# A change to a kernel

A Trainium2 kernel in raw Bass. Each change is traced through the code before it is run; then its result is given, and at the end why.

## The inputs

From the reference program:

~~~python
D_MODEL = 1024
BATCH = 1
SEQ = 512
DEPTH = 2
N_MIXERS = 2
HEAD_DIM = 128
N_MAIN_HEADS = 12
N_MEM_HEADS = 4
N_MEM = 256
INNER = (N_MAIN_HEADS + N_MEM_HEADS) * HEAD_DIM
MAIN_W = N_MAIN_HEADS * HEAD_DIM
MEM_W = N_MEM_HEADS * HEAD_DIM
RET_KEY_DIM = HEAD_DIM // 2
BLOCK_Q = 128
RET_CHUNK = 128
ROPE_BASE = 10000.0
EPS = 1e-6
NEG = -1e30
FOX_IN = 3 * MAIN_W + N_MAIN_HEADS + MEM_W + INNER
RET_IN = 2 * N_MAIN_HEADS * RET_KEY_DIM + MAIN_W + MEM_W + INNER
N_FOX = len(range(0, DEPTH, N_MIXERS))
N_RET = len(range(1, DEPTH, N_MIXERS))
DEPTH_2 = 1
DILATED_PATTERNS = ((128, 1), (512, 4), (2048, 16))
N_GROUPS = len(DILATED_PATTERNS)
HEADS_PER_GROUP = 4
N_HEADS_A = N_GROUPS * HEADS_PER_GROUP
QKV_WIDTH = N_HEADS_A * HEAD_DIM
ATTN_OUT = HEADS_PER_GROUP * HEAD_DIM
CONV_DIM = D_MODEL
CONV_WIDTH = 31
D_FF = 2816
FFN_CONV_WIDTH = 3
N_BUCKETS = 32
MAX_DISTANCE = 2048
IN_WIDTH = 3 * QKV_WIDTH + 2 * CONV_DIM + 2 * D_MODEL
RMS_EPS = 1e-6
LN_EPS = 1e-5
def setup_inputs(seed=0):
    out = dict(first_inputs(seed))
    for name, value in second_inputs(seed + 1).items():
        if name != "x":
            out[name + "_2"] = value
    return out
def setup_inputs(seed=0):
    import zlib
    import numpy as np
    out = dict(_drawn_inputs(seed))
    spreads = {}
    factors = {'mem_norm_g': 8.0, 'b_gate_2': 8.0, 'conv_ln_b_2': 3.381, 'ffn_conv_b_2': 3.38}
    for name, (base, spread) in spreads.items():
        noise = np.random.default_rng([zlib.crc32(name.encode()), seed]).standard_normal(out[name].shape)
        drawn = base * np.exp(spread * noise) if base else spread * noise
        out[name] = __import__('jax').numpy.asarray(drawn.astype(out[name].dtype))
    for name, factor in factors.items():
        out[name] = (out[name] * factor).astype(out[name].dtype)
    return out
~~~

## The kernel

This version passes the check below. Parts that the changes do not touch are left out, as marked.

~~~python
from contextlib import ExitStack
from typing import NamedTuple
import concourse.bass as bass
import numpy as np
from concourse import mybir
F32 = mybir.dt.float32
F32R = mybir.dt.float32r
BF16 = mybir.dt.bfloat16
ALU = mybir.AluOpType
ACT = mybir.ActivationFunctionType
AX = mybir.AxisListType.X
P = 128
S = 512
D = 1024
KC = D // P
# ... lines 16 to 33 left out
FFC = 3
D_FF = 2816
FC = D_FF // P
# ... lines 37 to 46 left out
RING = 4
HI_AHEAD, LO_AHEAD = 3, 2
class Phase(NamedTuple):
# ... lines 50 to 53 left out
    def n(self, i, b):
        return i * self.nb + (self.B + b)
    def place(self, par, b):
        return par * self.nb + self.B + b
    def slot(self, par, b):
        return self.place(par, b) % RING
    def g(self, i, k):
        return i * self.ng + (self.G + k)
    def bank(self, k):
        return (self.G + k) % 2
# ... lines 64 to 77 left out
V_MPRE, V_MPOST, V_FPRE, V_FPOST, V_ROWS = 72, 80, 88, 96, 104
V_FINALPRE, V_HALFGATE, V_COLS = 104, 112, 128
def build(nc, t, out):
    PH, TOTAL = phases()
    order = list(PH)
    ctx = ExitStack()
    with ctx:
# ... lines 85 to 88 left out
        def sem(name):
            return ctx.enter_context(nc.semaphore(name))
        X = sb("X", [P, KC, S])
        Hh = sb("Hh", [P, KC, S], F32R)
        Hl = sb("Hl", [P, KC, S], F32R)
        whi = [sb(f"whi{s}", [P, KC, P], F32R) for s in range(RING)]
        with ExitStack() as landing:
            wraw = [sb(f"wraw{s}", [P, KC, P], F32, landing) for s in range(RING)]
        wlo = [sb(f"wlo{s}", [P, KC, P], F32R) for s in range(RING)]
        ident = sb("ident", [P, P])
        mean_d = sb("mean_d", [P, P])
        vec = sb("vec", [P, V_COLS])
        dwT = sb("dwT", [P, KC * CONV + 8])
        ffT = sb("ffT", [P, 4 * 2 * FC])
        rms = sb("rms", [P, S])
        acc = sb("acc", [P, S])
        sq = sb("sq", [P, S])
        sq2 = sb("sq2", [P, S])
# ... lines 107 to 146 left out
        with ExitStack() as two:
# ... lines 148 to 169 left out
            with ExitStack() as mix:
                Gh = sb("Gh", [P, KC, S], F32R, mix)
                Gl = sb("Gl", [P, KC, S], F32R, mix)
                ya = sb("ya", [P, S], F32, mix)
                mixed = sb("mixed", [P, S], F32, mix)
        with ExitStack() as three:
            Y = sb("Y", [P, KC, S], F32, three)
# ... lines 177 to 183 left out
        proj = [pb(f"proj{i}") for i in range(2)]
        A = [pb(f"A{i}") for i in range(4)]
        PV = pb("PV")
        VT = pb("VT")
# ... lines 188 to 209 left out
        w_landed = [sem(f"w_landed{s}") for s in range(RING)]
        w_hi = sem("w_hi")
        w_lo = sem("w_lo")
        w_used = sem("w_used")
        evac = sem("evac")
        in_x, in_mem, in_vec, in_const = sem("in_x"), sem("in_mem"), sem("in_vec"), sem("in_const")
        in_rope, in_bucket, in_c, in_btab = sem("in_rope"), sem("in_bucket"), sem("in_c"), sem("in_btab")
        in_decay = [sem(f"in_decay{e}") for e in range(2)]
        act_turn, sp_turn, dve_turn = sem("act_turn"), sem("sp_turn"), sem("dve_turn")
        c_stored, b_stored, c_masked = sem("c_stored"), sem("b_stored"), sem("c_masked")
        dve_own, act_own = sem("dve_own"), sem("act_own")
        rb_set = sem("rb_set")
        turned0 = sem("turned0")
        taken0 = sem("taken0")
        mem_sq, mem_rms, mem_scaled, mem_turned, mem_hi, mem_lo = (sem(x) for x in ("mem_sq", "mem_rms", "mem_scaled", "mem_turned", "mem_hi", "mem_lo"))
        b_made, b_out, o_last = sem("b_made"), sem("b_out"), sem("o_last")
        h_hi, h_ready = sem("h_hi"), sem("h_ready")
        sq_ready, sq2_ready, acc_done = sem("sq_ready"), sem("sq2_ready"), sem("acc_done")
        stats, rms_ready, sq2_scaled = sem("stats"), sem("rms_ready"), sem("sq2_scaled")
        f_step, f_act, c_ready = sem("f_step"), sem("f_act"), sem("c_ready")
        scores, maxed, exped, normed = sem("scores"), sem("maxed"), sem("exped"), sem("normed")
        turned, probs_out, pv_done, o_done = sem("turned"), sem("probs_out"), sem("pv_done"), sem("o_done")
        v_turned, v_out, z_tanh, gated = sem("v_turned"), sem("v_out"), sem("z_tanh"), sem("gated")
        r_scores, r_decayed, r_pv, r_ob, r_ms, r_rms, r_out = (sem(x) for x in ("r_scores", "r_decayed", "r_pv", "r_ob", "r_ms", "r_rms", "r_out"))
        r_half = sem("r_half")
        r_vturned, r_v, r_swap, r_roped, r_tanh, r_table = (sem(x) for x in ("r_vturned", "r_v", "r_swap", "r_roped", "r_tanh", "r_table"))
        g_tanh, g_in, g_conv = sem("g_tanh"), sem("g_in"), sem("g_conv")
        l_mean, l_centred, l_sq, l_var, l_rms, l_normed, l_tanh, l_gated, l_hi, l_lo = (sem(x) for x in (
            "l_mean", "l_centred", "l_sq", "l_var", "l_rms", "l_normed", "l_tanh", "l_gated", "l_hi", "l_lo"))
        d_scores, d_maxed, d_normed, d_turned, d_out, d_pv = (sem(x) for x in ("d_scores", "d_maxed", "d_normed", "d_turned", "d_out", "d_pv"))
        d_exped, d_stored, d_came, d_diff, d_weights, d_factor = (sem(x) for x in ("d_exped", "d_stored", "d_came", "d_diff", "d_weights", "d_factor"))
        d_vturned, d_v, d_hi, d_lo = sem("d_vturned"), sem("d_v"), sem("d_hi"), sem("d_lo")
        m_tanh, m_mixed, m_hi, m_lo = sem("m_tanh"), sem("m_mixed"), sem("m_hi"), sem("m_lo")
        u_conv0, u_tanh, u_f, u_hi, u_lo = (sem(x) for x in ("u_conv0", "u_tanh", "u_f", "u_hi", "u_lo"))
# ... lines 244 to 249 stand in the diff
            if not isinstance(value, int) or value > 0:
                eng.wait_ge(s, value)
        def apart(eng, counter):
            eng.sem_inc(counter, 1)
        class Own:
            def __init__(self, eng, s):
                self.eng, self.s, self.base, self.k = eng, s, 0, 0
            def mark(self, ins):
                ins.then_inc(self.s, 1)
                self.k += 1
            def settle(self):
                self.eng.wait_ge(self.s, self.base + self.k)
            def turns(self, first, last, per, i):
                self.start = self.base + self.k
                self.base, self.k, self.per = self.start + (i - first) * per, 0, per
                self.end = self.start + (last - first) * per
# ... lines 266 to 318 left out
        PART = ((0, 4 * P), (4 * P, 3 * P), (7 * P, 4 * P), (11 * P, 4 * P))
# ... lines 320 to 324 left out
        def ret_place(e, j):
            bank, at = ((A[e], 0), (A[2 + e], 0), (PV, 2 * P * e), (A[2 + e], 3 * P))[j]
# ... lines 327 to 330 left out
        def _(sp):
# ... lines 332 to 341 left out
            for half in range(2):
                at = slice(half * S, (half + 1) * S)
                sp.dma_start(xin[:, :, at], rows_by(t["x"][0], "(a p) n -> p a n")[:, :, at]).then_inc((in_x, in_x_late)[half], 16)
# ... lines 345 to 392 left out
        def _(pool):
            def split(name, i, b, par=0):
                ph = PH[name]
                n, s = ph.n(i, b) + LO_AHEAD, (ph.place(par, b) + LO_AHEAD) % RING
                if isinstance(n, int) and n >= TOTAL:
                    return
                r = rows_of(name, i, b, LO_AHEAD)
                pool.wait_ge(w_hi, n + 1)
                pool.tensor_tensor(wlo[s][:, 0:r, :], wraw[s][:, 0:r, :], whi[s][:, 0:r, :].bitcast(F32), ALU.subtract).then_inc(w_lo, 1)
            pool.memset(rb[:], 1.0).then_inc(rb_set, 1)
            for n in range(LO_AHEAD):
                pool.wait_ge(w_hi, n + 1)
                pool.tensor_tensor(wlo[n][:], wraw[n][:], whi[n][:].bitcast(F32), ALU.subtract).then_inc(w_lo, 1)
            split("forget", 0, 0)
            def fox_turn(i):
# ... lines 408 to 425 left out
                if isinstance(i, int) and i == 0:
                    pool.wait_ge(in_mask, 16)
                pool.tensor_tensor(cdiag[:].rearrange("p (a b) -> p a b", a=NT), cbias[:].rearrange("p (a b) -> p a b", a=NT),
                                   maskf.unsqueeze(1).broadcast_to([P, NT, P]), ALU.add).then_inc(c_masked, 1)
            def ret_turn(i, par):
                for e in range(2):
                    since(pool, r_decayed, 2 * i + (e - 1))
                    src = t["c_decay"][2 * i + e] if isinstance(i, int) else t["c_decay"][bass.ds(2 * i + e, 1)].rearrange("a p n -> (a p) n")
                    pool.dma_start(decay[e][:], src).then_inc(in_decay[e], 16)
                for b in range(6):
                    split("ret", i, b, par)
            def turns(name):
                pars = pairs(name)
                with pool.Fori(0, TURNS[name] // pars) as h:
# ... lines 440 to 443 left out
            with pool.Fori(1, HEADS) as i:
                fox_turn(i)
            turns("mem0")
            turns("wo0")
            pool.wait_ge(maxed, HEADS)
            ret_turn(0, 0)
            ret_turn(1, 1)
            with pool.Fori(1, HEADS // 4) as h:
                for par in range(2):
                    ret_turn(h * 2 + par, par)
            for name in ("mem1", "wo1", "glu"):
                turns(name)
            pool.wait_ge(b_stored, 16)
            pool.wait_ge(rms_ready, 4)
            for g in range(GROUPS):
# ... lines 459 to 466 stand in the diff
        @block.scalar
        def _(act):
            own = Own(act, act_own)
            f = act.activation
            def split(name, i, b, par=0):
                ph = PH[name]
                n, n0 = ph.n(i, b) + HI_AHEAD, ph.place(par, b) + HI_AHEAD
                if isinstance(n, int) and n >= TOTAL:
                    return
                s = n0 % RING
                act.wait_ge(w_landed[s], landed(ph, i, n0, par))
                r = rows_of(name, i, b, HI_AHEAD)
                since(act, w_used, n - (RING - 1))
                f(whi[s][:, 0:r, :], wraw[s][:, 0:r, :], ACT.Copy).then_inc(w_hi, 1)
# ... lines 481 to 484 left out
            def rms_of(src, dst, k, ready=stats):
                act.wait_ge(ready, k)
                own.mark(f(src[:], src[:], ACT.Ln, bias=EPS))
                own.settle()
                f(dst[:], src[:], ACT.Exp, scale=-0.5).then_inc(rms_ready, 1)
            def first_hi(n):
                act.wait_ge(w_landed[n], 16)
                f(whi[n][:], wraw[n][:], ACT.Copy).then_inc(w_hi, 1)
            def first_h(c):
                act.wait_ge(x_done, c + 1)
                f(Hh[:, c, :], X[:, c, :], ACT.Identity, scale=vec[:, V_NORM + c:V_NORM + c + 1]).then_inc(h_hi, 1)
# ... lines 496 to 504 left out
            for c in range(X_DVE, KC):
                act.wait_ge(turned0, 2 + c)
                f(X[:, c, :], x_bank[c][:], ACT.Copy).then_inc(x_done, 1)
# ... lines 508 to 511 left out
            for i in range(NT):
                if i:
                    act.wait_ge(x_squared, i)
                f(memsq[:], xin[:, i, :], ACT.Square, accum_out=x_sums[:, i:i + 1]).then_inc(x_squared, 1)
# ... lines 516 to 518 left out
            f(x_roots, x_logs, ACT.Exp, scale=-0.5).then_inc(x_rooted, 1)
            split("fox", 0, 0)
            act.wait_ge(in_mem, 16)
            for a in range(MT):
                if a:
                    act.wait_ge(mem_sq, a)
                f(memsq[:], memin[:, a, :], ACT.Square, accum_out=small[:, 20 + a:21 + a]).then_inc(mem_sq, 1)
# ... lines 526 to 528 left out
            f(small[:, 24:26], small[:, 22:24], ACT.Exp, scale=-0.5).then_inc(mem_rms, 1)
# ... lines 530 to 534 left out
            def mem_high(c):
                act.wait_ge(mem_turned, c + 1)
                f(Mh[:, c, :], A[c % 4][:, 0:NMEM], ACT.Identity, scale=vec[:, V_MEM + c:V_MEM + c + 1]).then_inc(mem_hi, 1)
# ... lines 538 to 552 left out
            def z_and_v(name, i, u):
                act.wait_ge(evac, PH[name].g(i, 3) + 1)
                f(ztanh[:], z[0][:], ACT.Tanh, scale=0.5).then_inc(z_tanh, 1)
                act.wait_ge(v_turned, u + 1)
                w = S if name == "fox" else NMEM
                f(vtok[0][:].rearrange("p a b -> p (a b)")[:, 0:w], VT[:, 0:w], ACT.Copy).then_inc(v_out, 1)
# ... lines 559 to 578 left out
            def ret_square(r, e):
                act.wait_ge(r_pv, r + 1)
                since(act, r_ms, r - 1)
                f(osq[e][:], ret_sum[e][:], ACT.Square).then_inc(r_ob, 1)
            def ret_rms(r, e):
# ... lines 584 to 588 left out
                f(A[2 + e][:], A[2 + e][:], ACT.Exp, scale=-0.5).then_inc(r_rms, 1)
            def ret_tanh(i, e):
                act.wait_ge(evac, PH["ret"].g(i, 4 + e) + 1)
                since(act, r_table, i * 2 + e)
                f(ztanh[:], z[e][:], ACT.Tanh, scale=0.5).then_inc(r_tanh, 1)
            def ret_swap(i, b):
                ph = PH["ret"]
                act.wait_ge(w_used, ph.n(i, b) + 1)
                src = proj[ph.bank(b)]
# ... lines 598 to 600 left out
            def ret_vtok(r, e):
                act.wait_ge(r_vturned, r + 1)
                f(vtok[e][:].rearrange("p a b -> p (a b)"), VT[:], ACT.Copy).then_inc(r_v, 1)
            def ret_turn(i, before, par):
# ... lines 605 to 610 left out
                if not before:
                    act.wait_ge(rms_ready, 2)
# ... lines 613 to 689 left out
            act.wait_ge(stats, 2)
            own.mark(f(VT[:], VT[:], ACT.Ln, bias=EPS))
            own.settle()
            f(rms1[:], VT[:], ACT.Exp, scale=-0.5).then_inc(rms_ready, 1)
            rms_of(VT, rms, 3)
            def glu_turn(i, par):
# ... lines 696 to 698 left out
                f(ctanh, cgate, ACT.Tanh, scale=0.5).then_inc(g_tanh, 1)
# ... lines 700 to 702 left out
            def d_exp(h, lay):
                act.wait_ge(d_maxed, 2 * h + lay + 1)
                for i in range(NT):
                    at, w = unit(lay, i)
# ... lines 707 to 717 left out
            def d_norm(h):
# ... lines 719 to 721 left out
                for lay in range(2):
                    for i in range(NT):
                        at, w = unit(lay, i)
                        ins = f(dS[:, at:at + w], dS[:, at:at + w], ACT.Identity, scale=d_top[:, 4 * lay + i:4 * lay + i + 1])
                    ins.then_inc(d_normed, 1)
            def d_copy(h, x, bank):
                act.wait_ge(d_turned, 4 * h + x + 1)
                at, w = PART[x]
                f(dST[:, at:at + w], A[bank][:, 0:w], ACT.Copy).then_inc(d_out, 1)
            def d_result(h):
                act.wait_ge(d_pv, h + 1)
                f(Ah[:, h, :], PV[:], ACT.Copy).then_inc(d_hi, 1)
            def d_vtok(h, g):
                act.wait_ge(d_vturned, GROUPS * h + g + 1)
                f(dv[g][:].rearrange("p a b -> p (a b)"), VT[:], ACT.Copy).then_inc(d_v, 1)
            def layer_norm(b):
# ... lines 738 to 742 left out
                if b == 4:
# ... lines 744 to 747 left out
                    f(A[3][:], A[3][:], ACT.Exp, scale=-0.5).then_inc(l_rms, 1)
                if 5 <= b < 9:
                    for c in (2 * b - 10, 2 * b - 9):
# ... lines 751 to 754 left out
                        f(squares[:, c, :], C[:, c, :], ACT.Tanh, scale=0.5).then_inc(l_tanh, 1)
                if 6 <= b < 10:
                    for c in (2 * b - 12, 2 * b - 11):
                        act.wait_ge(l_gated, c + 1)
                        f(Ch[:, c, :], C[:, c, :], ACT.Copy, scale=0.5).then_inc(l_hi, 1)
# ... lines 760 to 787 left out
            def mix_tanh(i, b):
                act.wait_ge(evac, PH["mix"].g(i, b) + 1)
                base = V_HALFGATE + 8 * b
                col = vec[:, base + i:base + i + 1] if isinstance(i, int) else vec[:, bass.ds(i + base, 1)]
                apart(act, act_turn)
                f((ta, tc)[b][:], mg[:], ACT.Tanh, scale=0.5, bias=col).then_inc(m_tanh, 1)
            def mix_hi(i):
                act.wait_ge(m_mixed, i + 1)
                apart(act, act_turn)
                f(Gh[:, i, :] if isinstance(i, int) else Gh[:, bass.ds(i, 1), :].rearrange("p a n -> p (a n)"),
                  mixed[:], ACT.Copy, scale=0.5).then_inc(m_hi, 1)
            last = JOINED - 1
            for b in range(3):
                split("mix", 0, b)
# ... lines 802 to 809 left out
            split("mix", 0, 3)
            with act.Fori(1, KC) as i:
                split("mix", i, 0)
                mix_hi(i - 1)
                mix_tanh(i, 0)
                split("mix", i, 1)
                mix_tanh(i, 1)
                split("mix", i, 2)
                split("mix", i, 3)
            mix_hi(KC - 1)
            def post_square(name, c, k, gi):
                act.wait_ge(evac, gi + 1)
                act.wait_ge(acc_done, k)
# ... lines 823 to 843 stand in the diff
            def up_last(i):
                act.wait_ge(u_f, i + 1)
                apart(act, act_turn)
                f(Fh[:, i, :] if isinstance(i, int) else Fh[:, bass.ds(i, 1), :].rearrange("p a n -> p (a n)"),
                  ff[:], ACT.Copy).then_inc(u_hi, 1)
            def up_turn(i, before, par):
                ph = PH["up"]
                for b, (src, dst) in enumerate(((ug, A[par]), (uv, A[2 + par]))):
                    split("up", i, b, par)
                    act.wait_ge(evac, ph.g(i, b) + 1)
                    apart(act, act_turn)
                    f(dst[:], src[:, FFC - 1:FFC - 1 + S], ACT.Identity, scale=taps_of(i, 2, b), bias=taps_of(i, 3, b)).then_inc(u_conv0, 1)
                    if before and b == 0:
                        up_last(i - 1)
                act.wait_ge(u_gate, i + 1)
                f(gelu[:], A[par][:], ACT.Gelu_apprx_tanh).then_inc(u_tanh, 1)
            up_turn(0, False, 0)
            up_turn(1, True, 1)
            with act.Fori(1, FC // 2 - 1) as h:
                for par in range(2):
                    up_turn(h * 2 + par, True, par)
            up_turn(FC - 2, True, 0)
            up_turn(FC - 1, True, 1)
            up_last(FC - 1)
            def down_turn(i):
                for b in range(6):
                    split("down", i, b, i % 2)
                    if b % 3 == 2:
                        kk = b // 3
                        post_square("down", i * 2 + kk, i * 2 + (3 * KC + kk), PH["down"].g(i, kk))
# ... lines 874 to 876 left out
            rms_of(VT, rms, 5)
            for x in (0, 1, 2, 3, 6, 7):
                h, i = divmod(x, NT)
                act.wait_ge(o_turned, x + 1)
                f(otile[:, i, h * S:(h + 1) * S], piece[x][:], ACT.Copy).then_inc(o_act, 1)
        @block.vector
        def _(dve):
            own = Own(dve, dve_own)
            tt, ts, stt = dve.tensor_tensor, dve.tensor_scalar, dve.scalar_tensor_tensor
            def ch(x, c):
                return x[:, c, :] if isinstance(c, int) else x[:, bass.ds(c, 1), :].rearrange("p a n -> p (a n)")
            def arrived(name, i, b):
                dve.wait_ge(w_used, PH[name].n(i, b) + 1)
            dve.memset(mean_d[:], 1.0 / D)
            dve.memset(tops8, -3e38)
            dve.wait_ge(turned0, 1)
            dve.tensor_copy(vec[:, 0:16], PV[:, 0:16]).then_inc(taken0, 1)
            def take_x(c):
                dve.wait_ge(turned0, 2 + c)
                dve.tensor_copy(X[:, c, :], x_bank[c][:]).then_inc(x_done, 1)
            def first_low(c):
                dve.wait_ge(h_hi, c + 1)
                stt(Hl[:, c, :], x_bank[c][:], vec[:, V_NORM + c:V_NORM + c + 1], Hh[:, c, :].bitcast(F32),
                    ALU.mult, ALU.subtract).then_inc(h_ready, 1)
# ... lines 901 to 908 left out
            dve.tensor_copy(f_x, proj[PH["forget"].bank(0)][0:HEADS, :]).then_inc(evac, 1)
# ... lines 910 to 913 left out
            ts(rms[:], A[3][:], float(D), None, ALU.mult).then_inc(rms_ready, 1)
            dve.wait_ge(rms_ready, 1)
            fox = PH["fox"]
            arrived("fox", 0, 0)
            stt(q[:], proj[fox.bank(0)][:], SCALE, rms[:], ALU.mult, ALU.mult).then_inc(evac, 1)
# ... lines 919 to 933 left out
            tt(k[:], proj[fox.bank(1)][:], rms[:], ALU.mult).then_inc(evac, 1)
# ... lines 935 to 938 left out
            ts(vec[:, V_HALFGATE:V_HALFGATE + 16], vec[:, V_BGATE:V_BGATE + 16], 0.5, None, ALU.mult).then_inc(taken0, 1)
            for x in range(2):
                dve.wait_ge(b_made, x + 1)
                dve.tensor_copy(bias_rows[:, x * 448:(x + 1) * 448], (VT, PV)[x][0:HEADS, 0:448]).then_inc(b_out, 1)
            dve.wait_ge(f_act, 2)
            tt(f_a, f_a, f_x, ALU.subtract).then_inc(f_step, 1)
            dve.wait_ge(f_step, 3)
            dve.tensor_tensor_scan(f_b, f_one, f_a, 0.0, ALU.mult, ALU.add).then_inc(c_ready, 1)
            def mem_low(c):
                dve.wait_ge(mem_hi, c + 1)
                stt(Ml[:, c, :], A[c % 4][:, 0:NMEM], vec[:, V_MEM + c:V_MEM + c + 1], Mh[:, c, :].bitcast(F32),
                    ALU.mult, ALU.subtract).then_inc(mem_lo, 1)
# ... lines 951 to 954 left out
            tt(vT[:], proj[fox.bank(2)][:], rms[:], ALU.mult).then_inc(evac, 1)
            dve.wait_ge(turned0, 3 + KC)
            ts(dwT[:, 0:KC * CONV], PV[:, 0:KC * CONV], 0.5, None, ALU.mult)
            dve.tensor_copy(ffT[:], PV[:, 256:256 + 8 * FC]).then_inc(taken0, 1)
# ... lines 959 to 961 left out
            tt(z[0][:], proj[fox.bank(3)][:], rms[:], ALU.mult).then_inc(evac, 1)
# ... lines 963 to 992 left out
            def gate_of(u):
                dve.wait_ge(z_tanh, u + 1)
                stt(gate[0][:], ztanh[:], 1.0, z[0][:], ALU.add, ALU.mult).then_inc(gated, 1)
            def head_out(u, head, last=False):
                dve.wait_ge(pv_done, u + 1)
                dve.wait_ge(gated, u + 1)
                stt(ob[0][:], PV[:], 0.5, gate[0][:], ALU.mult, ALU.mult).then_inc(o_done, 1)
# ... lines 1000 to 1007 left out
            def softmax_turn(name, i, u, before, head):
# ... lines 1009 to 1017 left out
                stt(q[:] if name == "fox" else qm, proj[ph.bank(0)][:], SCALE, rms[:], ALU.mult, ALU.mult).then_inc(evac, 1)
# ... lines 1019 to 1186 left out
            for c in range(KC):
                ph = PH["glu"]
                arrived("glu", c, 0)
                tt(cval, proj[ph.bank(0)][:], rms[:], ALU.mult).then_inc(evac, 1)
# ... lines 1191 to 1193 left out
                tt(cgate, proj[ph.bank(1)][:], rms[:], ALU.mult).then_inc(evac, 1)
# ... lines 1195 to 1198 left out
                stt(cin[:, c, CONV - 1:], ctanh, 1.0, cval, ALU.add, ALU.mult).then_inc(g_in, 1)
                dve.wait_ge(g_in, c + 1)
            def d_soft(h, lay):
                dve.wait_ge(in_btab, 16 * GROUPS)
                for i in range(NT):
                    dve.wait_ge(d_scores, 8 * h + 4 * lay + 2 * (i // 2) + 2)
                    at, w = unit(lay, i)
# ... lines 1206 to 1232 left out
            def d_result(h):
                dve.wait_ge(d_hi, h + 1)
                tt(Al[:, h, :], PV[:], Ah[:, h, :].bitcast(F32), ALU.subtract).then_inc(d_lo, 1)
            def layer_norm(b):
                if b == 2:
                    dve.wait_ge(l_mean, 1)
                    for c in range(KC):
                        tt(C[:, c, :], C[:, c, :], A[3][:], ALU.subtract).then_inc(l_centred, 1)
# ... lines 1241 to 1244 left out
                if 6 <= b < 10:
                    for c in (2 * b - 12, 2 * b - 11):
                        dve.wait_ge(l_tanh, c + 1)
                        stt(C[:, c, :], squares[:, c, :], 1.0, C[:, c, :], ALU.add, ALU.mult).then_inc(l_gated, 1)
                if 7 <= b:
                    for c in (2 * b - 14, 2 * b - 13):
                        dve.wait_ge(l_hi, c + 1)
                        stt(Cl[:, c, :], C[:, c, :], 0.5, Ch[:, c, :].bitcast(F32), ALU.mult, ALU.subtract).then_inc(l_lo, 1)
            ph = PH["dil"]
            last = JOINED - 1
            for h in range(JOINED):
                for b in range(9):
# ... lines 1257 to 1259 left out
                    src, scale = proj[ph.bank(nb)][:], rms[:]
                    if g:
                        src, scale = residues(src), residues(scale)
                    order_of = side_by_side if g else (lambda x: x)
                    if c == 0:
                        stt(order_of(dq[g][:]), src, SCALE, scale, ALU.mult, ALU.mult).then_inc(evac, 1)
                    elif c == 1:
                        tt(order_of(dk[g][:, ::-1]), src, scale, ALU.mult).then_inc(evac, 1)
                    else:
                        since(dve, d_vturned, GROUPS * h + g)
                        tt(order_of(dvT[:, ::-1]), src, scale, ALU.mult).then_inc(evac, 1)
# ... lines 1271 to 1290 left out
            def mix_gate(i, b):
                arrived("mix", i, b)
                tt(mg[:], proj[PH["mix"].bank(b)][:], rms[:], ALU.mult).then_inc(evac, 1)
            def mix_norm(i):
                col = vec[:, V_FINAL + i:V_FINAL + i + 1] if isinstance(i, int) else vec[:, bass.ds(i + V_FINAL, 1)]
                own.mark(stt(ch(X, i), ch(X, i), col, rms1[:], ALU.mult, ALU.mult))
            def mix_conv(i):
                arrived("mix", i, 2)
                dve.wait_ge(m_tanh, i * 2 + 2)
                stt(yc[:], tc[:], 1.0, proj[PH["mix"].bank(2)][:], ALU.add, ALU.mult).then_inc(evac, 1)
            def mix_sum(i):
                arrived("mix", i, 3)
                stt(ya[:], ta[:], 1.0, proj[PH["mix"].bank(3)][:], ALU.add, ALU.mult).then_inc(evac, 1)
                dve.wait_ge(evac, PH["mix"].g(i, 3) + 1)
                tt(mixed[:], ya[:], yc[:], ALU.add).then_inc(m_mixed, 1)
            def mix_lo(i):
                dve.wait_ge(m_hi, i + 1)
                stt(ch(Gl, i), mixed[:], 0.5, ch(Gh, i).bitcast(F32), ALU.mult, ALU.subtract).then_inc(m_lo, 1)
# ... lines 1309 to 1317 left out
            with dve.Fori(1, KC) as i:
                own.turns(1, KC, 1, i)
                mix_gate(i, 0)
                mix_lo(i - 1)
                dve.wait_ge(m_tanh, i * 2 + 1)
                mix_gate(i, 1)
                mix_norm(i)
                mix_conv(i)
                mix_sum(i)
            own.after()
            mix_lo(KC - 1)
            def add_square(k):
                dve.wait_ge(sq_ready, k)
                dve.wait_ge(acc_done, k - 1)
                tt(acc[:], acc[:], sq[:], ALU.add).then_inc(acc_done, 1)
# ... lines 1333 to 1358 stand in the diff
            dve.wait_ge(rms_ready, 6)
            def taps_of(i, tap, b):
                at = tap * 2 * FC + b * FC
                return ffT[:, i + at:i + at + 1] if isinstance(i, int) else ffT[:, bass.ds(i + at, 1)]
            def up_f(i, par):
                dve.wait_ge(u_tanh, i + 1)
                stt(ff[:], gelu[:], 1.0, A[2 + par][:], ALU.mult, ALU.mult).then_inc(u_f, 1)
            def up_lo(i):
                dve.wait_ge(u_hi, i + 1)
                tt(ch(Fl, i), ff[:], ch(Fh, i).bitcast(F32), ALU.subtract).then_inc(u_lo, 1)
# ... lines 1369 to 1378 stand in the diff
                for b, (src, dst) in enumerate(((ug, A[par]), (uv, A[2 + par]))):
                    dve.wait_ge(u_conv0, i * 2 + (b + 1))
                    own.mark(stt(dst[:], src[:, 1:1 + S], taps_of(i, 1, b), dst[:], ALU.mult, ALU.add))
                    own.settle()
                    ins = stt(dst[:], src[:, 0:S], taps_of(i, 0, b), dst[:], ALU.mult, ALU.add)
                    if b == 0:
                        ins.then_inc(u_gate, 1)
                    else:
                        own.mark(ins)
            up_turn(0, False, 0)
            up_turn(1, True, 1)
            with dve.Fori(1, FC // 2 - 1) as h:
                own.turns(1, FC // 2 - 1, 6, h)
# ... lines 1392 to 1394 left out
            up_turn(FC - 2, True, 0)
            up_turn(FC - 1, True, 1)
            own.settle()
            up_f(FC - 1, 1)
            up_lo(FC - 1)
            dve.wait_ge(stats, 4)
            own.mark(dve.memset(acc[:], 0.0))
            own.settle()
            def down_turn(i):
                for b in range(6):
                    if b % 3 == 2:
                        kk = b // 3
                        arrived("down", i, b)
                        dve.tensor_copy(ch(Y, i * 2 + kk), proj[PH["down"].bank(kk)][:]).then_inc(evac, 1)
                        add_square(i * 2 + (3 * KC + kk + 1))
# ... lines 1410 to 1415 stand in the diff
                    stt(Y[:, c, :], Y[:, c, :], vec[:, V_FPOST + c:V_FPOST + c + 1], rms[:], ALU.mult, ALU.mult).then_inc(y_scaled, 1)
                if step:
                    c = step - 1
                    dve.wait_ge(y_scaled, KC + c + 1)
                    tt(X[:, c, :], X[:, c, :], Y[:, c, :], ALU.add).then_inc(x_done, 1)
            for i in range(2):
                dve.wait_ge(o_turned, NT + i + 1)
                dve.tensor_copy(otile[:, i, S:2 * S], piece[NT + i][:]).then_inc(o_dve, 1)
        @block.tensor
        def _(pe):
            mm = pe.matmul
            def products(name, i, b, kk, acts, n=S, first=True, last=True, chunks=KC, each=None, par=0):
                ph = PH[name]
                s = ph.slot(par, b)
                if first:
                    since(pe, evac, ph.g(i, kk) - 1)
                pe.wait_ge(w_lo, ph.n(i, b) + 1)
                dst = proj[ph.bank(kk)][:, 0:n]
                ah, al, base = acts
                for c in range(chunks):
                    if each:
                        each(c)
                    xh, xl = ah[:, base + c, 0:n], al[:, base + c, 0:n]
                    mm(dst, whi[s][:, c, :], xh, start=(first and c == 0), stop=False)
                    mm(dst, whi[s][:, c, :], xl, start=False, stop=False)
                    ins = mm(dst, wlo[s][:, c, :], xh, start=False, stop=(last and c == chunks - 1))
                ins.then_inc(w_used, 1)
            H = (Hh, Hl, 0)
            M = (Mh, Ml, 0)
            pe.wait_ge(in_const, 32)
            pe.transpose(PV[:, 0:16], vrows[0:16, :], ident[0:16, 0:16]).then_inc(turned0, 1)
            def turn_x(c):
# ... lines 1448 to 1450 left out
                if c > 5:
                    pe.wait_ge(h_ready, c - 5)
# ... lines 1453 to 1457 left out
            def forget_part(c):
                pe.wait_ge(h_ready, c + 1)
# ... lines 1460 to 1462 left out
                if c == KC - 1:
                    ins.then_inc(w_used, 1)
# ... lines 1465 to 1469 left out
            pe.wait_ge(w_lo, 1)
# ... lines 1471 to 1480 left out
            pe.wait_ge(w_lo, 2)
            for c in range(KC):
                ins = mm(to_q, wlo[s_q][:, c, :], Hh[:, c, :], start=False, stop=(c == KC - 1))
            ins.then_inc(w_used, 1)
            def spread_roots(c):
                if c == 3:
                    pe.wait_ge(x_diag, 1)
                    mm(A[3][:], mean_d[:], sq[:], start=True, stop=True).then_inc(x_spread, 1)
# ... lines 1489 to 1492 left out
            for x in range(2):
                mm((VT, PV)[x][0:HEADS, 0:448], rb[:], hot[:, x * 448:(x + 1) * 448], start=True, stop=True).then_inc(b_made, 1)
# ... lines 1495 to 1498 left out
            def first_mem(c):
                if c == 5:
                    pe.wait_ge(mem_scaled, MT)
                    pe.wait_ge(taken0, 2)
                    pe.wait_ge(rms_ready, 1)
# ... lines 1504 to 1518 left out
            def fox_scores(u):
                pe.wait_ge(evac, PH["fox"].g(u, 1) + 1)
                since(pe, probs_out, u)
                for i in range(NT):
                    w = P * (i + 1)
                    mm(A[i][:, 0:w], q[:, i * P:(i + 1) * P], k[:, 0:w], start=True, stop=True).then_inc(scores, 1)
            def mem_scores(name, i, u):
                pe.wait_ge(evac, PH[name].g(i, 1) + 1)
                pe.wait_ge(probs_out, u)
                for j in range(NT):
                    mm(A[j][:, 0:NMEM], qm[:, j * P:(j + 1) * P], km, start=True, stop=True).then_inc(scores, 1)
# ... lines 1530 to 1644 left out
            def statistics(k, bank=VT, source=acc):
                pe.wait_ge(acc_done, k)
                mm(bank[:], mean_d[:], source[:], start=True, stop=True).then_inc(stats, 1)
# ... lines 1648 to 1679 left out
            products("glu", 0, 0, 0, H, each=lambda c: pe.wait_ge(h_ready, 2 * KC + c + 1))
# ... lines 1681 to 1690 left out
            def d_score(h, lay):
# ... lines 1692 to 1697 left out
                for i in range(NT):
# ... lines 1699 to 1703 left out
                    else:
                        at, w = S - P * (i + 1), unit(0, i)[1]
                        ins = mm(A[bank][:, col:col + w], dq[0][:, i * P:(i + 1) * P], dk[0][:, at:at + w], start=True, stop=True)
                    ins.then_inc(d_scores, 1)
            def d_turn(h, x, bank):
                pe.wait_ge(d_normed, 2 * h + (1 if x < 2 else 2))
                at, w = PART[x]
# ... lines 1711 to 1713 left out
            def d_weigh_band(h):
# ... lines 1715 to 1717 left out
                for i in range(NT):
                    at, w = unit(0, i)
# ... lines 1720 to 1722 left out
            def d_weigh_residues(h, half):
                pe.wait_ge(d_out, 4 * h + 3 + half)
                pe.wait_ge(d_v, GROUPS * (h + 1))
                for r in (2 * half, 2 * half + 1):
                    at, w = unit(1, r)
# ... lines 1728 to 1738 left out
            for h in range(JOINED):
                for b in range(9):
# ... lines 1741 to 1757 left out
                    if b == 7:
                        if h == 0:
                            pe.wait_ge(rms_ready, 4)
# ... lines 1761 to 1763 left out
                    if h == JOINED - 1 and b == 1:
                        pe.wait_ge(g_conv, KC)
                        for c in range(KC):
                            ins = mm(A[3][:], mean_d[:], C[:, c, :], start=(c == 0), stop=(c == KC - 1))
                        ins.then_inc(l_mean, 1)
                    if h == JOINED - 1 and b == 3:
                        pe.wait_ge(l_sq, 1)
                        for c in range(KC):
                            ins = mm(A[3][:], mean_d[:], squares[:, c, :], start=(c == 0), stop=(c == KC - 1))
                        ins.then_inc(l_var, 1)
            h = JOINED - 1
            for b in range(3):
                if b == 2:
                    pe.wait_ge(l_lo, KC)
                products("mix", 0, b, b, (Ch, Cl, 0) if b == 2 else H)
# ... lines 1779 to 1781 left out
                    for x in range(4):
                        d_turn(h, x, x)
                if b == 1:
                    d_weigh_band(h)
                    d_weigh_residues(h, 0)
                    d_weigh_residues(h, 1)
            pe.wait_ge(d_lo, JOINED)
            products("mix", 0, 3, 3, (Ah, Al, 0), chunks=JOINED)
            with pe.Fori(1, KC) as i:
                products("mix", i, 0, 0, H)
                products("mix", i, 1, 1, H)
                products("mix", i, 2, 2, (Ch, Cl, 0))
                products("mix", i, 3, 3, (Ah, Al, 0), chunks=JOINED)
            products("out", 0, 0, 0, (Gh, Gl, 0), each=lambda c: pe.wait_ge(m_lo, c + 1))
# ... lines 1796 to 1817 stand in the diff
                        products("up", h * 2 + par, b, b, H, par=par)
            def down_turn(i):
                for b in range(6):
                    kk, x = divmod(b, 3)
                    if b < 3:
                        pe.wait_ge(u_lo, min(8 * (x + 1), FC))
                    products("down", i, b, kk, (Fh, Fl, 8 * x), first=(x == 0), last=(x == 2), chunks=(8, 8, 6)[x], par=i % 2)
            for i in range(KC // 2):
                down_turn(i)
            statistics(4 * KC)
            for x in range(2 * NT):
                h, i = divmod(x, NT)
                pe.wait_ge(x_done, 2 * KC + 4 * (h + 1))
                for c in range(4):
                    ins = pe.transpose(piece[x][:, c * P:(c + 1) * P], X[:, 4 * h + c, i * P:(i + 1) * P], ident[:])
                ins.then_inc(o_turned, 1)
def tables():
# ... lines 1835 to 1847 left out
    for g, (window, r, step) in enumerate(((128, 1, 1), (512, 4, 4), (2048, 16, 4))):
        for x in range(HOT[g]):
            n = (x - (P - 1)) * step
# ... lines 1851 to 1875 left out
~~~

## The check

Each version is built for the chip and then run in the instruction-level simulator with its race detector on. The run must end, and the outputs must be finite and agree with the reference within bounds. A version can fail by a data race, a semaphore race, a deadlock, NaN or inf, wrong values, a read of memory that it has not written, or a refusal by the build. The simulator fills memory that was never written with NaN and refuses most reads of bytes that still belong to an earlier tile. The race detector takes semaphore waits and drains, with what follows from them, as order. Queue order serves between TensorE's matmuls and transposes, except in the row-tile case below; on another engine it does not order a compute instruction's write after an earlier compute instruction's read, whatever the distance. It also counts as data races, when nothing orders them, two engines on one PSUM bank and 32-partition quadrant, reads included; two matmuls from different row tiles of one tiling mode into one bank and quadrant; and two Pool instructions in which different Q7 cores both read or both write the same 16 partitions, the cores being counted from each operand's start partition. A wait on an engine's compute instruction covers its earlier compute instructions. Most reads of SBUF or PSUM bytes last written under another tensor's name are refused, padding included.

## Change 1, to the kernel above

~~~diff
--- before.py
+++ after.py
@@ -244,6 +244,7 @@
         u_gate = sem("u_gate")
         x_squared, x_rooted, x_diag, x_spread = sem("x_squared"), sem("x_rooted"), sem("x_diag"), sem("x_spread")
         in_mask, in_x_late = sem("in_mask"), sem("in_x_late")
+        sq_last, x_kept, x_added = sem("sq_last"), sem("x_kept"), sem("x_added")
         x_done, y_scaled, x_sq, x_sq_used = sem("x_done"), sem("y_scaled"), sem("x_sq"), sem("x_sq_used")
         o_turned, o_act, o_dve, stored = sem("o_turned"), sem("o_act"), sem("o_dve"), sem("stored")
         def since(eng, s, value):
@@ -459,8 +460,23 @@
                 pool.dma_start(btab[:, :, BAND_AT[g]:BAND_AT[g] + BAND[g]], bias_ap(g)).then_inc(in_btab, 16)
             for b in range(9 * JOINED):
                 split("dil", 0, b)
-            for name in ("mix", "out", "up"):
+            for name in ("mix", "out"):
                 turns(name)
+            split("up", 0, 0)
+            for c in range(1, KC):
+                pool.wait_ge(x_sq, c + 1)
+                if c == 1:
+                    pool.tensor_tensor(acc[:], sq[:], sq2[:], ALU.add).then_inc(x_added, 1)
+                else:
+                    pool.wait_ge(x_added, c - 1)
+                    pool.tensor_tensor(acc[:], acc[:], (sq, sq2)[c % 2][:], ALU.add).then_inc(x_added, 1)
+            split("up", 0, 1)
+            split("up", 1, 0, 1)
+            split("up", 1, 1, 1)
+            with pool.Fori(1, FC // 2) as h:
+                for par in range(2):
+                    for b in range(2):
+                        split("up", h * 2 + par, b, par)
             for i in range(TURNS["down"]):
                 for b in range(6):
                     split("down", i, b, i % 2)
@@ -823,21 +839,31 @@
                 apart(act, act_turn)
                 yc_ = Y[:, c, :] if isinstance(c, int) else Y[:, bass.ds(c, 1), :].rearrange("p a n -> p (a n)")
                 f(sq[:], yc_, ACT.Square).then_inc(sq_ready, 1)
-            with act.Fori(0, KC // 4) as h:
-                for par in range(2):
-                    i = h * 2 + par
-                    for b in range(2):
-                        split("out", i, b, par)
-                        post_square("out", i * 2 + b, i * 2 + (2 * KC + b), PH["out"].g(i, b))
+            for c in range(KC):
+                i, b = divmod(c, 2)
+                split("out", i, b, i % 2)
+                if c < KC - 1:
+                    post_square("out", c, 2 * KC + c, PH["out"].g(i, b))
             logs()
-            rms_of(VT, rms, 4)
-            for c in range(KC):
+            act.wait_ge(w_used, PH["out"].n(KC // 2 - 1, 1) + 1)
+            f(sq2[:], proj[PH["out"].bank(1)][:], ACT.Square).then_inc(sq_last, 1)
+            rms_of(VT, VT, 4)
+            def up_high(c):
                 act.wait_ge(x_done, KC + c + 1)
-                f(Hh[:, c, :], X[:, c, :], ACT.Identity, scale=vec[:, V_FPRE + c:V_FPRE + c + 1]).then_inc(h_hi, 1)
-                since(act, x_sq_used, c - 1)
-                f((sq, sq2)[c % 2][:], X[:, c, :], ACT.Square).then_inc(x_sq, 1)
+                f(Hh[:, c, :], A[c % 4][:], ACT.Identity, scale=vec[:, V_FPRE + c:V_FPRE + c + 1]).then_inc(h_hi, 1)
+            def up_keep(c):
+                act.wait_ge(h_ready, 3 * KC + c + 1)
+                if c > 1:
+                    act.wait_ge(x_added, max(1, c - 2))
+                f((sq, sq2)[c % 2][:], A[c % 4][:], ACT.Square).then_inc(x_sq, 1)
+                f(X[:, c, :], A[c % 4][:], ACT.Copy).then_inc(x_kept, 1)
+            up_high(0)
+            for c in range(1, KC):
+                up_high(c)
+                up_keep(c - 1)
+            up_keep(KC - 1)
             logs()
-            rms_of(VT, rms, KC, x_sq_used)
+            rms_of(VT, rms, 1, x_sq_used)
             def taps_of(i, tap, b):
                 at = tap * 2 * FC + b * FC
                 return ffT[:, i + at:i + at + 1] if isinstance(i, int) else ffT[:, bass.ds(i + at, 1)]
@@ -1333,26 +1359,33 @@
             dve.wait_ge(stats, 3)
             own.mark(dve.memset(acc[:], 0.0))
             own.settle()
-            with dve.Fori(0, KC // 2) as i:
-                for b in range(2):
-                    arrived("out", i, b)
-                    dve.tensor_copy(ch(Y, i * 2 + b), proj[PH["out"].bank(b)][:]).then_inc(evac, 1)
-                    add_square(i * 2 + (2 * KC + b + 1))
+            for c in range(KC):
+                i, b = divmod(c, 2)
+                arrived("out", i, b)
+                if c == KC - 1:
+                    dve.wait_ge(sq_last, 1)
+                dve.tensor_copy(Y[:, c, :], proj[PH["out"].bank(b)][:]).then_inc(evac, 1)
+                if c < KC - 1:
+                    add_square(2 * KC + c + 1)
+            dve.sem_inc(acc_done, 1)
+            def up_scale(c):
+                since(dve, x_kept, c - 3)
+                stt(A[c % 4][:], Y[:, c, :], vec[:, V_MPOST + c:V_MPOST + c + 1], VT[:], ALU.mult, ALU.mult).then_inc(y_scaled, 1)
+            def up_add(c):
+                dve.wait_ge(y_scaled, c + 1)
+                tt(A[c % 4][:], X[:, c, :], A[c % 4][:], ALU.add).then_inc(x_done, 1)
+            def up_low(c):
+                dve.wait_ge(h_hi, 3 * KC + c + 1)
+                stt(Hl[:, c, :], A[c % 4][:], vec[:, V_FPRE + c:V_FPRE + c + 1], Hh[:, c, :].bitcast(F32),
+                    ALU.mult, ALU.subtract).then_inc(h_ready, 1)
             dve.wait_ge(rms_ready, 5)
-            for step in range(KC + 2):
-                if step < KC:
-                    c = step
-                    stt(Y[:, c, :], Y[:, c, :], vec[:, V_MPOST + c:V_MPOST + c + 1], rms[:], ALU.mult, ALU.mult).then_inc(y_scaled, 1)
-                if 0 <= step - 1 < KC:
-                    c = step - 1
-                    dve.wait_ge(y_scaled, c + 1)
-                    tt(X[:, c, :], X[:, c, :], Y[:, c, :], ALU.add).then_inc(x_done, 1)
-                if 0 <= step - 2:
-                    c = step - 2
-                    dve.wait_ge(x_done, KC + c + 1)
-                    dve.wait_ge(h_hi, 3 * KC + c + 1)
-                    stt(Hl[:, c, :], X[:, c, :], vec[:, V_FPRE + c:V_FPRE + c + 1], Hh[:, c, :].bitcast(F32),
-                        ALU.mult, ALU.subtract).then_inc(h_ready, 1)
+            up_scale(0)
+            up_add(0)
+            for c in range(1, KC):
+                up_scale(c)
+                up_add(c)
+                up_low(c - 1)
+            up_low(KC - 1)
             dve.memset(ug[:, 0:FFC - 1], 0.0)
             own.mark(dve.memset(uv[:, 0:FFC - 1], 0.0))
             own.settle()
@@ -1369,10 +1402,14 @@
             def up_turn(i, before, par):
                 ph = PH["up"]
                 own.settle()
+                first = isinstance(i, int) and i == 1
                 for b, src in enumerate((ug, uv)):
                     arrived("up", i, b)
-                    tt(src[:, FFC - 1:FFC - 1 + S], proj[ph.bank(b)][:], rms[:], ALU.mult).then_inc(evac, 1)
+                    bank = (PV, A[3])[b] if first else proj[ph.bank(b)]
+                    tt(src[:, FFC - 1:FFC - 1 + S], bank[:], rms[:], ALU.mult).then_inc(evac, 1)
                     if before and b == 0:
+                        if first:
+                            dve.wait_ge(evac, ph.g(1, 0) + 1)
                         up_f(i - 1, 1 - par)
                     elif before:
                         up_lo(i - 1)
@@ -1410,6 +1447,7 @@
             for i in range(KC // 2):
                 down_turn(i)
             dve.wait_ge(rms_ready, 7)
+            dve.wait_ge(x_kept, KC)
             for step in range(KC + 1):
                 if step < KC:
                     c = step
@@ -1796,22 +1834,39 @@
             products("out", 0, 1, 1, (Gh, Gl, 0))
             for b in range(2):
                 products("out", 1, b, b, (Gh, Gl, 0), par=1)
-            with pe.Fori(1, KC // 4) as h:
-                for par in range(2):
-                    for b in range(2):
-                        products("out", h * 2 + par, b, b, (Gh, Gl, 0), par=par)
-            statistics(3 * KC)
-            def square_and_split(c):
-                if c == 0:
-                    pe.wait_ge(rms_ready, 5)
-                pe.wait_ge(x_sq, c + 1)
-                ins = mm(VT[:], mean_d[:], (sq, sq2)[c % 2][:], start=(c == 0), stop=(c == KC - 1))
-                ins.then_inc(x_sq_used, 1)
+            for b in range(2):
+                products("out", 2, b, b, (Gh, Gl, 0))
+            def sum_most(c):
+                if c == 5:
+                    pe.wait_ge(acc_done, 3 * KC - 1)
+                    mm(VT[:], mean_d[:], acc[:], start=True, stop=False)
+            products("out", 3, 0, 0, (Gh, Gl, 0), par=1)
+            products("out", 3, 1, 1, (Gh, Gl, 0), par=1, each=sum_most)
+            pe.wait_ge(sq_last, 1)
+            mm(VT[:], mean_d[:], sq2[:], start=False, stop=True).then_inc(stats, 1)
+            up = PH["up"]
+            together = ((proj[up.bank(0)], up.slot(0, 0)), (proj[up.bank(1)], up.slot(0, 1)), (PV, up.slot(1, 0)))
+            pe.wait_ge(evac, up.g(0, 0))
+            pe.wait_ge(w_lo, up.n(1, 0) + 1)
+            for c in range(KC):
                 pe.wait_ge(h_ready, 3 * KC + c + 1)
-            products("up", 0, 0, 0, H, each=square_and_split)
-            products("up", 0, 1, 1, H)
-            for b in range(2):
-                products("up", 1, b, b, H, par=1)
+                for bank, at in together:
+                    mm(bank[:], whi[at][:, c, :], Hh[:, c, :], start=(c == 0), stop=False)
+                    mm(bank[:], whi[at][:, c, :], Hl[:, c, :], start=False, stop=False)
+                    ins = mm(bank[:], wlo[at][:, c, :], Hh[:, c, :], start=False, stop=(c == KC - 1))
+                    if c == KC - 1:
+                        ins.then_inc(w_used, 1)
+            at = up.slot(1, 1)
+            pe.wait_ge(w_lo, up.n(1, 1) + 1)
+            pe.wait_ge(x_kept, KC)
+            for c in range(KC):
+                if c == 4:
+                    pe.wait_ge(x_added, KC - 1)
+                    mm(VT[:], mean_d[:], acc[:], start=True, stop=True).then_inc(x_sq_used, 1)
+                mm(A[3][:], whi[at][:, c, :], Hh[:, c, :], start=(c == 0), stop=False)
+                mm(A[3][:], whi[at][:, c, :], Hl[:, c, :], start=False, stop=False)
+                ins = mm(A[3][:], wlo[at][:, c, :], Hh[:, c, :], start=False, stop=(c == KC - 1))
+            ins.then_inc(w_used, 1)
             with pe.Fori(1, FC // 2) as h:
                 for par in range(2):
                     for b in range(2):
~~~

### Trace

1. The hunks in order.
 - Names: semaphores `sq_last`, `x_kept`, `x_added`.
 - Pool: the "up" splits leave `turns`. One split comes first, then seven adds into `acc` from `sq`/`sq2`, then the other splits.
 - ACT: the "out" loop is unrolled. The last square goes to `sq2` from the proj bank, and `rms_of(VT, VT, 4)` writes PSUM. `up_high`/`up_keep` read `A[c % 4]` and fill `Hh`, `sq`/`sq2` and `X`. The final `rms_of` waits `x_sq_used` at 1.
 - DVE: the "out" copies are unrolled and a bare `sem_inc(acc_done)` is added. `up_scale`/`up_add`/`up_low` work through `A[c % 4]`.
 - DVE `up_turn`: turn 1 reads PV and `A[3]`.
 - DVE tail: `wait_ge(x_kept, KC)`.
 - PE: the "out" tail sums `acc` and `sq2` into VT. Three "up" weights then run together into proj 0, proj 1 and PV. The fourth runs into `A[3]`, with the `x_sq_used` matmul inside its loop.

2. `acc_done` on the out side. DVE adds for c=0..6, so `add_square` reaches 2·8+7 = 23. PE at c==5 of the last product waits `3 * KC - 1` = 23. Could the bare `dve.sem_inc(acc_done, 1)` supply that 23 while the add is in flight? Before it, DVE passes `arrived("out", 3, 1)`, and that `w_used` comes only after PE has passed its wait for 23. So the increment makes 24, after the add.

3. `sq2` and the last out bank. ACT waits `w_used` for out(3,1), squares proj into `sq2` and signals `sq_last`. DVE waits `sq_last` before copying the same bank, so the two engines do not meet there. PE waits `sq_last` before its `sq2` matmul. The VT group is start on `acc`, stop on `sq2`; matmuls between them go to another bank, so the first-matmul flag of the other group clears nothing in VT (the Trainium skill, PSUM page: bits are cleared per bank and quadrant). This closes.

4. VT as the scale. ACT does Ln in place, settles, then Exp into VT, and `rms_ready` goes to 5. DVE `wait_ge(rms_ready, 5)` precedes `up_scale`. Each `stt` there has one PSUM tensor, VT, with Y in SBUF; `up_add` has X in SBUF and A in PSUM; `up_low` has A in PSUM and Hh in SBUF. The PSUM page's limit of one PSUM tensor input holds for all three, and the PSUM writes are fp32.

5. The `A[c % 4]` ring, by count.
 - c=0: `up_scale` with no wait needed, `up_add` after `y_scaled` 1, `up_high` after `x_done` 9, `up_low` after `h_hi` 25, `up_keep` after `h_ready` 25.
 - c=4: `up_scale` waits `x_kept` 1, which is keep(0), the last reader of bank 0.
 - c=7: it waits `x_kept` 4, which is keep(3).
 No two engines share a bank at once. ACT issues high(0), high(1), keep(0); DVE issues low(0) within trip 1. So no cycle arises here.

6. `sq`/`sq2` with Pool. Pool's c=1 waits `x_sq` 2 and reads both. keep(2) waits `x_added` 1, keep(4) waits 2, keep(7) waits 5, which is Pool's c=5 read of `sq2`. Pool's c=2 waits `x_added` 1 before re-reading `acc`. Pool's first write of `acc` follows keep(1), which follows ACT's wait on `stats` 4, after PE read the old `acc`. This closes.

7. Weight supply for the together block. ACT's `split("out", 3, 1)` handles n+3. With B = `up.n(0,0)`, that is B−1+3 = B+2, which is up(1,0), so `w_hi` is B+3. Pool's `split("up", 0, 0)` handles B+2 and waits `w_hi` B+3, met. PE's `pe.wait_ge(w_lo, up.n(1, 0) + 1)` is B+3, met before the Pool adds. The together block runs.

8. Weight supply for the fourth weight, up(1,1), index B+3. Who makes its high part?
 - PE: `pe.wait_ge(w_lo, up.n(1, 1) + 1)`, i.e. B+4, stands before the loop that contains `mm(VT[:], mean_d[:], acc[:], ...).then_inc(x_sq_used, 1)`.
 - Pool: `w_lo` B+4 comes from `split("up", 0, 1)` (B+1+2). Inside, `pool.wait_ge(w_hi, n + 1)` is B+4.
 - ACT: `w_hi` B+4 comes from the split with n+3 = B+3, which is `split("up", 0, 0)`. It stands in `up_turn(0, False, 0)`, after `rms_of(VT, rms, 1, x_sq_used)`.
 - That `rms_of` begins with `act.wait_ge(ready, k)`, here `x_sq_used` ≥ 1.
 - `x_sq_used` gets its only increment from the PE matmul at c == 4, behind PE's wait for `w_lo` B+4.
 The circle is ACT waits PE, PE waits Pool, Pool waits ACT.

9. Can something break the circle? Could an earlier ACT split have run one further? The out loop makes exactly eight splits, as the old one did, and no split stands between it and `up_turn`; every ACT line from the out loop to `up_turn(0, False, 0)` is printed. Could "up" have another width? `split` uses b 0 and 1 and PE's loops `range(2)`, so `up.n(1, 1)` is B+3. The constants `HI_AHEAD, LO_AHEAD = 3, 2` are printed. A wait on the ACT queue holds everything behind it, the queue being strict FIFO. In the old code PE's statistics rode on `products("up", 0, 0, ...)`, which needed only `w_lo` B+1, so the circle is new.

10. Remaining places. DVE's turn 1 reads PV and `A[3]` after `arrived`, and `up_f(0)` then waits evac of that turn; DVE itself first waits `rms_ready` 6 and so stands with ACT. A second count looks short: `sq_ready` now gets seven out increments, while down's first `add_square(3 * KC + 1)` waits 25 through `dve.wait_ge(sq_ready, k)`. The bare increment makes up only `acc_done`. If the earlier total is 2·KC, as the k values suggest, the first down square gives 24, and ACT's next square waits `acc_done` 25: another stall, but later than step 8.

11. Weighing. Steps 2 to 6 show no race or illegal operand before the "up" stage. The circle in step 8 holds on every schedule and precedes the stall in step 10. The expectation is that ACT stops on `x_sq_used`, PE on `w_lo` and Pool on `w_hi`, and that the run never ends.

Verdict before the run: it deadlocks (chance of passing: 3 in 100).

### Result

The version deadlocked.

~~~text
DeadlockException: Deadlock detected!
simulate(): machine quiescent with 10 timeline(s) still parked — deadlock:
  Core 0: ACT waits for PE, PE waits for PL, PL waits for ACT.
  The program has branches, so an instruction said to be still to come may never run.
  Core 0: ACT is stuck at I-2929 (Activation, kernel.py:503): x_sq_used (Sem226) is 0 and must be >= 1. PE I-10158 (Matmult, kernel.py:1865) would add 1, but comes 13 instructions after I-10144, where PE is stuck.
  Core 0: PE is stuck at I-10144 (EventSemaphore, just before kernel.py:1866): w_lo (Sem105) is 244 and must be >= 245. PL I-1370 (TensorTensor, kernel.py:402) would add 1, but PL is stuck at it; 28 more instructions would add to it.
  Core 0: PL is stuck at I-1370 (TensorTensor, kernel.py:402): w_hi (Sem104) is 244 and must be >= 245. ACT I-2934 (Activation, kernel.py:496) would add 1, but comes 3 instructions after I-2929, where ACT is stuck; 32 more instructions would add to it.
  Core 0: DVE is stuck at I-5375 (EventSemaphore, just before kernel.py:1409): rms_ready (Sem144) is 5 and must be >= 6. ACT I-2931 (Activation, kernel.py:505) would add 1, but comes 1 instruction after I-2929, where ACT is s
~~~

## Trying a fix

Step 8 found it: ACT stands at `x_sq_used` 0 of 1, PE at `w_lo` 244 of 245, Pool at `w_hi` 244 of 245, so B+4 is 245. ACT's split must precede its statistics wait. Step 10's missing `sq_ready` increment is supplied too.

~~~diff
--- before.py
+++ after.py
@@ -847,4 +847,5 @@
             logs()
             act.wait_ge(w_used, PH["out"].n(KC // 2 - 1, 1) + 1)
+            apart(act, sq_ready)
             f(sq2[:], proj[PH["out"].bank(1)][:], ACT.Square).then_inc(sq_last, 1)
             rms_of(VT, VT, 4)
@@ -863,4 +864,5 @@
                 up_keep(c - 1)
             up_keep(KC - 1)
+            split("up", 0, 0)
             logs()
             rms_of(VT, rms, 1, x_sq_used)
@@ -876,5 +878,6 @@
                 ph = PH["up"]
                 for b, (src, dst) in enumerate(((ug, A[par]), (uv, A[2 + par]))):
-                    split("up", i, b, par)
+                    if before or b:
+                        split("up", i, b, par)
                     act.wait_ge(evac, ph.g(i, b) + 1)
                     apart(act, act_turn)
~~~

The early split needs only a landed weight and the last out product, so `w_hi` and `w_lo` can reach 245 before PE's statistics. The bare `sq_ready` increment follows the last out product, hence DVE's wait for 23, and down starts at 24 on both counters. A split made twice would break the ring, but turn 0 now skips it. Left-out loading lines and the unexecuted later stages remain the risk. Chance of passing: 77 in 100.

The patched version passed the check.

The pass confirms that ACT's early `split("up", 0, 0)` breaks the cycle; the patched version was not run on a chip. The patch cures the fault and keeps the joint products. The added `sq_ready` increment was not tested alone, and the forecast's 24 on both counters assumes 16 earlier increments on left-out lines. Putting PE's `acc` matmul, with its `x_added` wait, before the wait for `w_lo` B+4 would open the circle too; that was not run.

## Why change 1 failed

A wait whose only increment lies behind itself is never met; the rule comes from the code and the message. Before the change, the statistics rode on `products("up", 0, 0, 0, H, each=square_and_split)`, which needed only `w_lo` B + 1, with B = `up.n(0, 0)`. A chip would hang too: the Trainium skill on debugging hangs names unsatisfiable semaphore waits as a cause.

The trace in hindsight. The trace's verdict was right, and step 8 decided it.

Step 10 correctly has DVE held at `rms_ready` 6. Its second fault, seven out squares against eight, rests on left-out lines for the total of 16 before them. The patched version supplies the missing increment with `apart(act, sq_ready)`, and its pass agrees with the count; that stall on its own was not run. Step 2's 23 rests on the same kind of unseen earlier total, and step 9 on a `logs` body left out. The patched version keeps the ring and the `acc` adds of steps 5 and 6, and its pass agrees with those steps in the simulator.

To carry over. When an instruction that another engine waits for moves behind a later wait, as these statistics moved behind a later weight wait, follow that wait back through every engine that serves it, and check that none of them needs a step that stands behind a wait for the moved instruction. When an operation is taken out of a counted loop, recount each semaphore it raised.
